# A change to a kernel

A Trainium2 kernel in Tile for eight cores. Each change is traced through the code before it is run; then its result is given, and at the end why.

## The inputs

From the reference program:

~~~python
D_MODEL = 1024
BATCH = 1
SEQ = 512
DEPTH = 2
HEAD_DIM = 64
ROPE_THETA = 10000.0
NORM_EPS = 1e-6
BLOCK = 128
NEG_INF = -1e30
A_Q_HEADS = 8
A_KV_HEADS = 2
A_HALF_WINDOW = 128
B_GROUPS = ((128, 1), (512, 4), (2048, 16))
B_HEADS_PER_GROUP = 4
MOE_GROUPS = 4
EXPERTS_PER_GROUP = 8
N_EXPERTS = MOE_GROUPS * EXPERTS_PER_GROUP
EXPERT_TOP_K = 2
D_EXPERT = 256
MOE_CHUNK = 1024
A_Q_DIM = A_Q_HEADS * HEAD_DIM
A_KV_DIM = A_KV_HEADS * HEAD_DIM
B_DIM = B_HEADS_PER_GROUP * HEAD_DIM
IN_SPLITS = [A_Q_DIM, A_KV_DIM, A_KV_DIM] + [B_DIM] * (3 * len(B_GROUPS)) + [D_MODEL, D_MODEL]
D_IN = sum(IN_SPLITS)
IN_OFFSETS = [int(v) for v in np.cumsum(IN_SPLITS)[:-1]]
kernel_name = 'hybrid_gqa_dilated_hmoe_encoder'
_drawn_inputs = setup_float32
def setup_float32(seed: int = 0) -> dict:
    key = jax.random.key(0)
    ks = jax.random.split(key, 16)
    f32 = jnp.float32
    nrm = lambda k, shape, scale: jax.random.normal(k, shape, f32) * scale
    return {
        'x': jax.random.normal(ks[0], (BATCH, SEQ, D_MODEL), f32),
        'attn_norm_g': 1.0 + nrm(ks[1], (DEPTH, D_MODEL), 0.01),
        'w_in': nrm(ks[2], (DEPTH, D_MODEL, D_IN), D_MODEL ** -0.5),
        'a_sink': nrm(ks[3], (DEPTH, A_Q_HEADS), 0.5),
        'w_branch_a': nrm(ks[4], (DEPTH, A_Q_DIM, D_MODEL), A_Q_DIM ** -0.5),
        'w_branch_b': nrm(ks[5], (DEPTH, B_DIM, D_MODEL), B_DIM ** -0.5),
        'w_out': nrm(ks[6], (DEPTH, D_MODEL, D_MODEL), D_MODEL ** -0.5),
        'ffn_norm_g': 1.0 + nrm(ks[7], (DEPTH, D_MODEL), 0.01),
        'w_router_group': nrm(ks[8], (DEPTH, D_MODEL, MOE_GROUPS), D_MODEL ** -0.5),
        'b_router_group': nrm(ks[9], (DEPTH, MOE_GROUPS), 0.01),
        'w_router_expert': nrm(ks[10], (DEPTH, D_MODEL, N_EXPERTS), D_MODEL ** -0.5),
        'b_router_expert': nrm(ks[11], (DEPTH, N_EXPERTS), 0.01),
        'w_exp_gate': nrm(ks[12], (DEPTH, N_EXPERTS, D_MODEL, D_EXPERT), D_MODEL ** -0.5),
        'w_exp_up': nrm(ks[13], (DEPTH, N_EXPERTS, D_MODEL, D_EXPERT), D_MODEL ** -0.5),
        'w_exp_down': nrm(ks[14], (DEPTH, N_EXPERTS, D_EXPERT, D_MODEL), D_EXPERT ** -0.5),
        'final_norm_g': 1.0 + nrm(ks[15], (D_MODEL,), 0.01),
    }
def setup_float32(seed=0):
    import zlib
    import numpy as np
    out = dict(_drawn_inputs(seed))
    spreads = {}
    factors = {'attn_norm_g': 3.298,
     'a_sink': 64.0,
     'b_router_expert': 2.694,
     'final_norm_g': 32.805,
     'b_router_group': 6.032}
    for name, (base, spread) in spreads.items():
        noise = np.random.default_rng([zlib.crc32(name.encode()), seed]).standard_normal(out[name].shape)
        drawn = base * np.exp(spread * noise) if base else spread * noise
        out[name] = __import__('jax').numpy.asarray(drawn.astype(out[name].dtype))
    for name, factor in factors.items():
        out[name] = (out[name] * factor).astype(out[name].dtype)
    return out
def setup_inputs():
    return {k: jnp.asarray(v).astype(jnp.bfloat16) for k, v in setup_float32(0).items()}
~~~

## The kernel

This version passes the check below. Parts that the changes do not touch are left out, as marked.

~~~python
import numpy as np
import ml_dtypes
import concourse.bass as bass
from concourse import mybir
AX = ("core_a", "core_b", "hbm")
F32 = mybir.dt.float32
F32R = mybir.dt.float32r
F16 = mybir.dt.float16
BF16 = mybir.dt.bfloat16
ALU = mybir.AluOpType
ACT = mybir.ActivationFunctionType
X = mybir.AxisListType.X
G8 = [list(range(8))]
T = 512
D = 1024
EPS = 1e-6
CAP = 64
def input_shard_spec():
    return {
        "x": (None, None, AX),
        "attn_norm_g": (None, AX),
        "a_sink": (None, AX),
# ... lines 23 to 31 left out
def _constants():
# ... lines 33 to 41 left out
    cos = np.tile(np.cos(ang).astype(np.float32), (4, 1))
    sin = np.tile(np.sin(ang).astype(np.float32), (4, 1))
    f32 = np.concatenate([ident, rot, cos, sin], axis=1)
    NEG = -1e30
# ... lines 46 to 52 left out
    m0 = [np.where(np.abs(tk - (4 * q + r)) <= 64, 0.0, NEG) for r in range(4)]
    b16 = np.concatenate([ident, mask_a[:, 128:384], mask_a[:, 0:256], mask_a, m1, m2], axis=1).astype(bf)
    m0 = np.stack(m0, axis=1).astype(bf)
    ustrict = (np.arange(128)[:, None] < np.arange(128)[None, :]).astype(np.float32)
    iota = np.tile(np.arange(64, dtype=np.float32)[None, :], (128, 1))
    f16 = np.concatenate([ident, ustrict, np.ones((128, 128), np.float32), iota], axis=1).astype(np.float16)
    return f32, b16, m0, f16
def kernel(tc, ins, outs):
# ... lines 61 to 64 left out
    d_b16 = nc.inline_tensor(c_b16, name="cst_b16")
    d_m0 = nc.inline_tensor(c_m0, name="cst_m0")
    d_f16 = nc.inline_tensor(c_f16, name="cst_f16")
    with tc.sbuf_pool(name="cst", bufs=1) as cp, tc.sbuf_pool(name="wts", bufs=1) as wp, \
            tc.sbuf_pool(name="act", bufs=1) as ap, tc.sbuf_pool(name="tmp", bufs=2) as tp, \
            tc.psum_pool(name="ps", bufs=1) as pp:
        def bank(i, name, shape=(128, 512), dt=F32):
            return pp.tile(list(shape), dt, name=name, tag=f"b{i}", bufs=1)
        xin = cp.tile([128, 4, 128], BF16, name="xin")
        nc.sync.dma_start(out=xin[:], in_=ins["x"][0].rearrange("(i p) d -> p i d", p=128))
        cb = cp.tile([128, 1280], BF16, name="cb")
        nc.scalar.dma_start(out=cb[:, 0:128], in_=d_b16[:, 0:128])
        gl = cp.tile([5, 128], BF16, name="gl")
        nc.scalar.dma_start(out=gl[0:2, :], in_=ins["attn_norm_g"][:, :])
        nc.scalar.dma_start(out=gl[2:4, :], in_=ins["ffn_norm_g"][:, :])
        nc.scalar.dma_start(out=gl[4:5, :], in_=ins["final_norm_g"][:].rearrange("(o n) -> o n", o=1))
        cf = cp.tile([128, 1280], F32, name="cf")
        nc.scalar.dma_start(out=cf[:, 0:256], in_=d_f32[:, 0:256])
        c16 = cp.tile([128, 448], F16, name="c16")
        gb = cp.tile([128, 128], BF16, name="gb")
        pid_s = nc.sync.partition_id()
        pid_p = nc.tensor.partition_id()
        pid_v = nc.vector.partition_id()
        head_s = nc.sync.snap(pid_s // 2)
        kv_s = nc.sync.snap(pid_s // 4)
        par_s = nc.sync.snap(pid_s % 2)
        r2_p = nc.tensor.snap((pid_p % 2) * 2)
        r2_v = nc.vector.snap((pid_v % 2) * 2)
        r2_a = nc.scalar.snap((nc.scalar.partition_id() % 2) * 2)
        r2_g = nc.gpsimd.snap((nc.gpsimd.partition_id() % 2) * 2)
        ident_f = cf[:, 0:128]
        ident_b = cb[:, 0:128]
# ... lines 97 to 99 left out
        ident16 = c16[:, 0:128]
# ... lines 101 to 103 left out
        m0 = cp.tile([128, 2, 512], BF16, name="m0")
        W, WA, WB, WO, WR, BR, SK, EG, ED = [], [], [], [], [], [], [], [], []
        gofs = lambda g, t: 768 + g * 768 + t * 256
        def hold(dmas, inst):
            for d in dmas:
                tc.add_manual_dep(d.ins, inst.ins.name, mybir.DependencyInfo(mybir.DependencyClass.Sync, mybir.DependencyReason.DATA),
                                  reason="keeps the DMA queues free for the exchanges before it")
        def load_attn(l):
            first = []
            dma = lambda **kw: first.append(nc.sync.dma_start(**kw))
            wv = ins["w_in"][l].rearrange("(k p) n -> p k n", p=128)
            w = wp.tile([128, 8, 1024], BF16, name=f"win{l}", tag="win", bufs=2)
            sk = wp.tile([128, 1], BF16, name=f"sk{l}")
            dma(out=sk[:], in_=ins["a_sink"][l:l + 1, :].to_broadcast([128, 1]))
            SK.append(sk)
            def piece(dst, src, n=64):
                dma(out=w[:, :, dst:dst + n], in_=wv[:, :, src])
            piece(256, bass.ds(kv_s * 64 + 512, 64))
            piece(320, bass.ds(head_s * 64 + gofs(0, 1), 64))
            piece(0, bass.ds(pid_s * 64, 64))
            piece(64, bass.ds(head_s * 64 + gofs(0, 0), 64))
            if l == 0:
                dma(out=cf[:, 256:1280], in_=d_f32[:, 256:1280])
            piece(128, bass.ds(head_s * 64 + gofs(1, 0), 64))
            piece(192, bass.ds(head_s * 64 + gofs(2, 0), 64))
            piece(384, bass.ds(head_s * 64 + gofs(1, 1), 64))
            piece(448, bass.ds(head_s * 64 + gofs(2, 1), 64))
            piece(512, bass.ds(kv_s * 64 + 640, 64))
            piece(576, bass.ds(head_s * 64 + gofs(0, 2), 64))
            piece(640, bass.ds(head_s * 64 + gofs(1, 2), 64))
            piece(704, bass.ds(head_s * 64 + gofs(2, 2), 64))
            if l == 0:
                dma(out=cb[:, 128:1280], in_=d_b16[:, 128:1280])
                dma(out=m0[:], in_=d_m0[:, bass.ds(par_s * 2, 2), :])
                dma(out=c16[:], in_=d_f16[:, :])
            piece(768, bass.ds(pid_s * 128 + 3072, 128), 128)
            piece(896, bass.ds(pid_s * 128 + 4096, 128), 128)
            W.append(w)
            wa = wp.tile([128, 8, 128], BF16, name=f"wa{l}")
            wb = wp.tile([128, 4, 128], BF16, name=f"wb{l}")
            for hf in (0, 64):
                dma(out=wa[hf:hf + 64], in_=ins["w_branch_a"][l].rearrange("(r p) n -> p r n", p=64))
                dma(out=wb[hf:hf + 64], in_=ins["w_branch_b"][l].rearrange("(r p) n -> p r n", p=64))
            WA.append(wa)
            WB.append(wb)
            wo = wp.tile([128, 8, 128], BF16, name=f"wo{l}")
            dma(out=wo[:], in_=ins["w_out"][l].rearrange("(r p) n -> p r n", p=128))
            WO.append(wo)
            wr = wp.tile([128, 8, 13], BF16, name=f"wr{l}")
            br = wp.tile([128, 13], BF16, name=f"br{l}")
            wg = ins["w_router_group"][l].rearrange("(k p) n -> p k n", p=128)
            we = ins["w_router_expert"][l].rearrange("(k p) n -> p k n", p=128)
            bg, be = ins["b_router_group"], ins["b_router_expert"]
            oth = head_s * 8 + (4 - par_s * 4)
            for dst, n, wsrc, bsrc, o in ((0, 1, wg, bg, head_s), (1, 4, wg, bg, None), (5, 4, we, be, pid_s * 4), (9, 4, we, be, oth)):
                sl = slice(0, n) if o is None else bass.ds(o, n)
                dma(out=wr[:, :, dst:dst + n], in_=wsrc[:, :, sl])
                dma(out=br[:, dst:dst + n], in_=bsrc[l:l + 1, sl].to_broadcast([128, n]))
            WR.append(wr)
            BR.append(br)
            return first
        def load_experts(l, part=None):
            first = []
            dma = lambda **kw: first.append(nc.sync.dma_start(**kw))
            if part != 1:
                eg = [wp.tile([128, 8, 512], BF16, name=f"eg{l}{e}", tag=f"eg{e}") for e in range(4)]
                for e in range(4):
                    dma(out=eg[e][:, :, 0:256], in_=ins["w_exp_gate"][l, e].rearrange("(k p) n -> p k n", p=128))
                    dma(out=eg[e][:, :, 256:512], in_=ins["w_exp_up"][l, e].rearrange("(k p) n -> p k n", p=128))
                EG.append(eg)
            if part != 0:
                ed = [wp.tile([128, 2, 1024], BF16, name=f"ed{l}{e}", tag=f"ed{e}") for e in range(4)]
                for e in range(4):
                    dma(out=ed[e][:], in_=ins["w_exp_down"][l, e].rearrange("(k p) n -> p k n", p=128))
                ED.append(ed)
            return first
        late = load_attn(0)[5:] + load_experts(0, 0)
        late.append(nc.sync.dma_start(out=gb[:], in_=ins["final_norm_g"][:].rearrange("(o n) -> o n", o=1).to_broadcast([128, 128])))
        ones_f = cp.tile([128, 128], F32, name="ones_f")
        nc.vector.memset(ones_f[:], 1.0)
        warm = cp.tile([128, 2], F32, name="warm")
        nc.scalar.activation(warm[:], ones_f[:, 0:2], ACT.Exp)
        ones_r = cp.tile([128, 128], F32R, name="ones_r")
        nc.vector.tensor_copy(out=ones_r[:], in_=ones_f[:])
        mhalf = cp.tile([128, 8], F32, name="mhalf")
        nc.vector.memset(mhalf[:], -0.5)
        gs = cp.tile([128, 5], F32, name="gs")
        gh = cp.tile([128, 5], F32, name="gh")
        xs = cp.tile([128, 512], F32, name="xs")
        xtp = bank(0, "xtp", (128, 512), BF16)
        for i in range(4):
            nc.tensor.transpose(xtp[:, i * 128:(i + 1) * 128], xin[:, i, :], ident_b)
        gtp = bank(1, "gtp", (128, 8), BF16)
        nc.tensor.transpose(gtp[:, 0:5], gl[:], cb[0:5, 0:5])
        nc.vector.tensor_copy(out=gs[:], in_=gtp[:, 0:5])
        nc.vector.tensor_scalar(out=gh[:], in0=gtp[:, 0:5], scalar1=0.5, scalar2=None, op0=ALU.mult)
        rotr = cp.tile([128, 128], F32R, name="rotr")
        nc.gpsimd.tensor_copy(out=rotr[:], in_=cf[:, 128:256])
        kh = cp.tile([128, 2, 256], F32R, name="kh")
        nc.vector.tensor_scalar(out=kh[:].rearrange("p g (a b) -> p (g a) b", a=2), in0=ones_f[:].unsqueeze(1).to_broadcast([128, 4, 128]),
                                scalar1=0.0, scalar2=None, op0=ALU.mult)
        H = (slice(0, 256), slice(256, 512))
        def exchange(pairs):
            with tc.collective(replica_groups=G8, shared_outs=[p[0] for p in pairs], sems=len(pairs)) as cc:
                incs = [cc.remote_dma_broadcast_einops(d, s_, remote_sem=cc.sems[j], **{m: pat}) for j, (d, s_, m, pat) in enumerate(pairs)]
                for j, p in enumerate(pairs):
                    cc.wait_inc(cc.sems[j], incs[j], acquire=[p[0]])
        def gather_of(dst, src):
            return (dst, src, "repeat", "R p f -> S p R f")
        def warm_pe(i, name, src, n):
            wb_ = bank(i, f"wm{name}", (128, src.shape[-1]))
            for _ in range(n):
                last = nc.tensor.matmul(wb_[:], ident_b, src, start=True, stop=True)
            return last
        def publish(ps, scale, xsg, gi, n, name):
            pay = ap.tile([128, 512], F16, name=f"pay{name}", tag="pay")
            pss = tp.tile([128, 16], F16, name=f"pss{name}", tag="pss")
            sq = tp.tile([128, 512], F32R, name=f"sq{name}", tag="sq", bufs=1)
            ssp = bank(7, f"ssp{name}", (128, 8, 2))
            for h in range(2):
                if gi == 4:
                    nc.vector.tensor_tensor(out=xs[:, H[h]], in0=ps[h], in1=xs[:, H[h]], op=ALU.add)
                    xtf = bank(h, f"xtf{h}", (128, 2, 128))
                    for i in range(2):
                        nc.tensor.transpose(xtf[:, i, :], xs[:, h * 256 + i * 128:h * 256 + (i + 1) * 128], ident_f)
                    nc.vector.tensor_tensor(out=pay[:, H[h]].rearrange("p (i d) -> p i d", i=2), in0=xtf[:],
                                            in1=gb[:].unsqueeze(1).to_broadcast([128, 2, 128]), op=ALU.mult)
                elif xsg is None:
                    nc.vector.tensor_scalar(out=pay[:, H[h]], in0=ps[h], scalar1=gs[:, gi:gi + 1], scalar2=None, op0=ALU.mult)
                    nc.vector.tensor_copy(out=xs[:, H[h]], in_=ps[h])
                else:
                    g = (gs if scale == 1.0 else gh)[:, gi:gi + 1]
                    nc.vector.scalar_tensor_tensor(out=pay[:, H[h]], in0=ps[h], scalar=g, in1=xsg[:, H[h]], op0=ALU.mult, op1=ALU.add)
                    nc.vector.scalar_tensor_tensor(out=xs[:, H[h]], in0=ps[h], scalar=scale, in1=xs[:, H[h]], op0=ALU.mult, op1=ALU.add)
                nc.scalar.activation(sq[:, H[h]], ps[h] if xsg is None and gi != 4 else xs[:, H[h]], ACT.Square)
                for i in range(2 * h, 2 * h + 2):
                    nc.tensor.matmul(ssp[:, i, :], sq[:, i * 128:(i + 1) * 128], ones_r[:, 0:2], start=True, stop=True)
            sqr = sq[:].rearrange("d (l r) -> d r l", r=4)
            for i in range(n - 4):
                nc.tensor.matmul(ssp[:, 4 + i, :], sqr[:, i, :], ones_r[:, 0:2], start=True, stop=True)
            nc.vector.tensor_scalar(out=pss[:, 0:n], in0=ssp[:, 0:n, 0], scalar1=1.0 / D, scalar2=None, op0=ALU.mult)
            fin = nc.vector.scalar_tensor_tensor(out=pss[:, n:2 * n], in0=ssp[:, 0:n, 0], scalar=1.0 / D, in1=pss[:, 0:n], op0=ALU.mult, op1=ALU.subtract)
            if gi < 4:
                warm_pe(6, name, pay[:], 4)
            if gi == 0:
                hold(late, fin)
            xg = [ap.tile([128, 8, 256], F16, name=f"xg{name}{h}", tag=f"xg{h}") for h in range(2)]
            sg = tp.tile([128, 8, 2 * n], F16, name=f"sg{name}", tag="sg")
            exchange([gather_of(xg[h][:], pay[:, H[h]]) for h in range(2)] + [gather_of(sg[:], pss[:, 0:2 * n])])
            s2 = tp.tile([128, 16], F32, name=f"s2{name}", tag="ss2")
            nc.vector.tensor_reduce(out=s2[:, 0:2 * n], in_=sg[:].rearrange("p r i -> p i r"), op=ALU.add, axis=X)
            ss = tp.tile([128, 8], F32, name=f"ss{name}", tag="ss")
            nc.vector.scalar_tensor_tensor(out=ss[:, 0:n], in0=s2[:, 0:n], scalar=EPS, in1=s2[:, n:2 * n], op0=ALU.add, op1=ALU.add)
            rt = tp.tile([128, 8], F32, name=f"rt{name}", tag="rt")
            for j in range(0, n, 4):
                nc.gpsimd.tensor_tensor(out=rt[:, j:j + 4], in0=ss[:, j:j + 4], in1=mhalf[:, 0:4], op=ALU.pow)
            return xg, rt
        def pre_scale(gi, name):
            xsg = ap.tile([128, 512], F32, name=f"xsg{name}", tag="xsg")
            nc.scalar.activation(xsg[:], xs[:], ACT.Copy, scale=gs[:, gi:gi + 1])
            return xsg
        def res(apx):
            return apx.rearrange("p (l r) -> p r l", r=4)
        def my_res(apx, eng_r2):
            return res(apx)[:, bass.ds(eng_r2, 2), :]
        src, xsg = [xtp[:, 0:256], xtp[:, 256:512]], None
        for l in range(2):
            w = W[l]
            xg, rt = publish(src, 1.0, xsg, l, 8, f"a{l}")
            xsg = pre_scale(2 + l, f"f{l}")
            tok = lambda k, i: xg[i // 2][:, k, (i % 2) * 128:(i % 2 + 1) * 128]
            def proj_half(ps, col, h):
                for k in range(8):
                    nc.tensor.matmul(ps[:, H[h]], w[:, k, col:col + 128], xg[h][:, k, :], start=(k == 0), stop=(k == 7))
            def proj_res(ps, col):
                for k in range(8):
                    nc.tensor.matmul(ps[:], w[:, k, col:col + 128], xh[:, k].rearrange("p r l -> p (r l)"), start=(k == 0), stop=(k == 7))
            def to_sb(ps, name):
                sb = tp.tile(list(ps.shape), F32R, name=f"sb{name}{l}", tag=f"ropesb{ps.shape[1]}")
                return sb, nc.scalar.copy(sb[:], ps[:])
            def rot(b, sb, name):
                ps2 = bank(b, f"pr{name}{l}", sb.shape)
                nc.tensor.matmul(ps2[:], rotr[:], sb[:], start=True, stop=True)
                return ps2
            xh = ap.tile([128, 8, 2, 128], F16, name=f"xh{l}", tag="ys0")
# ... lines 289 to 294 left out
            proj_half(pj2, 256, 1)
            sb2, cpy = to_sb(pj2, "t2")
            if l:
                hold(load_experts(1), cpy)
            rbp = bank(7, f"rbp{l}")
            dg = tp.tile([128, 4, 128], F32R, name=f"dg{l}", tag="dg", bufs=1)
            nc.vector.tensor_tensor(out=dg[:], in0=ident_f.unsqueeze(1).to_broadcast([128, 4, 128]),
                                    in1=rt[:, 0:4].unsqueeze(2).to_broadcast([128, 4, 128]), op=ALU.mult)
            nc.tensor.matmul(rbp[:], ones_r[:], dg[:].rearrange("p a b -> p (a b)"), start=True, stop=True)
            proj_half(pj0, 0, 1)
            sb0, _ = to_sb(pj0, "t0")
            cr = ap.tile([128, 512], F32, name=f"cr{l}", tag="cr")
            sr = ap.tile([128, 512], F32, name=f"sr{l}", tag="sr")
# ... lines 308 to 314 left out
            rb = ap.tile([128, 512], F32, name=f"rb{l}", tag="rb")
            nc.scalar.copy(rb[:], rbp[:])
            def rope(sb, ps2, name, half):
                n = 256 if half else 512
                a = tp.tile([128, n], F32, name=f"ra{name}{l}", tag="ropea")
                b = tp.tile([128, n], F32, name=f"rbb{name}{l}", tag="ropeb")
                if half:
                    v2 = lambda t: t[:].rearrange("p (r l) -> p r l", r=2)
                    nc.gpsimd.tensor_tensor(out=v2(a), in0=v2(sb), in1=my_res(cr[:], r2_g), op=ALU.mult)
                    nc.vector.tensor_tensor(out=v2(b), in0=v2(ps2), in1=my_res(sr[:], r2_v), op=ALU.mult)
                else:
                    nc.gpsimd.tensor_tensor(out=a[:], in0=sb[:], in1=cr[:], op=ALU.mult)
                    nc.vector.tensor_tensor(out=b[:], in0=ps2[:], in1=sr[:], op=ALU.mult)
                return a, b
            a2, b2 = rope(sb2, pr2, "t2", False)
            a, b = rope(sb0, pr0, "t0", False)
            kf = ap.tile([128, 512], F32R, name=f"kf{l}", tag="kf")
            nc.vector.tensor_tensor(out=kf[:], in0=a2[:], in1=b2[:], op=ALU.add)
            qa = ap.tile([64, 512], F32R, name=f"qa{l}", tag="qa")
            q0 = ap.tile([128, 2, 128], F32R, name=f"q0{l}", tag="q0")
# ... lines 335 to 355 left out
            sk8 = tp.tile([128, 2], F32, name=f"sk8{l}", tag="sk8")
            nc.vector.tensor_scalar(out=sk8[:, 0:1], in0=SK[l][:], scalar1=8.0, scalar2=None, op0=ALU.mult)
            nc.vector.tensor_copy(out=sk8[:, 1:2], in_=SK[l][:])
            st = tp.tile([128, 16], F32, name=f"st{l}", tag="st")
# ... lines 360 to 362 left out
            qh = ap.tile([128, 256], F32R, name=f"qh{l}", tag="qh")
# ... lines 364 to 376 left out
            vn = ap.tile([128, 4, 128], F16, name=f"vn{l}", tag="vn")
            vps = bank(2, f"vps{l}", (128, 4, 128))
            for i in range(4):
                for k in range(8):
                    nc.tensor.matmul(vps[:, i, :], tok(k, i), w[:, k, 512:640], start=(k == 0), stop=(k == 7))
            for i in range(4):
                nc.scalar.activation(vn[:, i, :], vps[:, i, :], ACT.Copy, scale=rt[:, i:i + 1])
            vh = ap.tile([128, 2, 128], F16, name=f"vh{l}", tag="vh")
            vps2 = bank(2, f"vps2{l}", (128, 2, 128))
            for i in range(2):
                for k in range(8):
                    nc.tensor.matmul(vps2[:, i, :], xh[:, k, i, :], w[:, k, 640:768], start=(k == 0), stop=(k == 7))
            for i in range(2):
                nc.scalar.activation(vh[:, i, :], vps2[:, i, :], ACT.Copy, scale=rt[:, 4:8][:, bass.ds(r2_a + i, 1)])
            pa = ap.tile([128, 1280], F16, name=f"pa{l}", tag="pa")
# ... lines 392 to 395 left out
            pb = ap.tile([128, 2, 768], F16, name=f"pb{l}", tag="pb")
            sb_ = [tp.tile([128, 8], F32, name=f"stb{i}{l}", tag=f"stb{i}") for i in range(2)]
            for i in range(2):
                nc.vector.tensor_reduce(out=sb_[i][:, 0:1], in_=s0[i][:], op=ALU.max, axis=X)
                nc.vector.tensor_reduce(out=sb_[i][:, 1:2], in_=sx[i][:].rearrange("p a b -> p (a b)"), op=ALU.max, axis=X)
                nc.vector.tensor_scalar(out=sb_[i][:, 2:3], in0=sb_[i][:, 0:1], scalar1=sb_[i][:, 1:2], scalar2=-0.125, op0=ALU.max, op1=ALU.mult)
                nc.scalar.activation(pb[:, i, 0:512], s0[i][:], ACT.Exp, bias=sb_[i][:, 2:3], scale=0.125, accum_out=sb_[i][:, 3:4])
                nc.scalar.activation(pb[:, i, 512:768], sx[i][:].rearrange("p a b -> p (a b)"), ACT.Exp, bias=sb_[i][:, 2:3], scale=0.125,
                                     accum_out=sb_[i][:, 4:5])
            nc.vector.tensor_add(out=st[:, 8:12], in0=st[:, 8:12], in1=st[:, 12:16])
# ... lines 406 to 408 left out
            pts = ap.tile([128, 10, 128], F16, name=f"pts{l}", tag="pts")
# ... lines 410 to 424 left out
            osa = ap.tile([128, 256], F16, name=f"osa{l}", tag="osa")
            nc.scalar.copy(osa[:], ova[:])
            oga = ap.tile([128, 8, 256], F16, name=f"oga{l}", tag="oga")
# ... lines 428 to 432 left out
            ptb = ap.tile([128, 2, 6, 128], F16, name=f"ptsb{l}", tag="ptsb")
# ... lines 434 to 445 left out
            osb = ap.tile([128, 128], F16, name=f"osb{l}", tag="osb")
            nc.vector.tensor_copy(out=osb[:], in_=ovb[:])
            ogb = ap.tile([128, 8, 128], F16, name=f"ogb{l}", tag="ogb")
            exchange([gather_of(oga[:], osa[:]), gather_of(ogb[:], osb[:])])
            th = []
            for j in range(2):
# ... lines 452 to 455 left out
                gr = tp.tile([128, 512], F32, name=f"gr{l}{j}", tag="ropea")
                nc.vector.tensor_tensor(out=gr[:], in0=gp[:], in1=rb[:], op=ALU.mult)
                t = ap.tile([128, 512], F16, name=f"th{l}{j}", tag=f"th{j}")
# ... lines 459 to 461 left out
            for r in range(8):
                for hf in range(2):
                    p_ = slice(64 * hf, 64 * hf + 64)
                    nc.tensor.matmul(ya[hf][:], WA[l][p_, r, :], oga[p_, r, :], start=(r == 0), stop=(r == 7))
            ma = [ap.tile([128, 256], F16, name=f"ma{h}{l}", tag=f"ma{h}") for h in range(2)]
            for h in range(2):
                nc.vector.scalar_tensor_tensor(out=ma[h][:], in0=th[0][:, H[h]], scalar=1.0, in1=ya[h][:], op0=ALU.add, op1=ALU.mult)
            yb = [bank(5 + hf, f"yb{hf}{l}", (128, 2, 128)) for hf in range(2)]
            for par in range(2):
# ... lines 471 to 475 left out
            ms = [ap.tile([128, 256], F16, name=f"ms{h}{l}", tag=f"ms{h}") for h in range(2)]
            for h in range(2):
                mb = tp.tile([128, 256], F16, name=f"mb{h}{l}", tag="mb")
# ... lines 479 to 481 left out
                nc.vector.tensor_add(out=ms[h][:], in0=ma[h][:], in1=mb[:])
            warm_pe(3, f"m{l}", ms[0][:], 14)
            mg = [ap.tile([128, 8, 256], F16, name=f"mg{h}{l}", tag=f"mg{h}") for h in range(2)]
            exchange([gather_of(mg[h][:], ms[h][:]) for h in range(2)])
            xop = [bank(h, f"xop{h}{l}", (128, 256)) for h in range(2)]
            for h in range(2):
                for r in range(8):
                    nc.tensor.matmul(xop[h][:], WO[l][:, r, :], mg[h][:, r, :], start=(r == 0), stop=(r == 7))
            xg, rt = publish([t[:] for t in xop], 0.5, xsg, 2 + l, 4, f"f{l}")
            if l == 0:
                xsg = pre_scale(1, "a1")
            tok = lambda k, i: xg[i // 2][:, k, (i % 2) * 128:(i % 2 + 1) * 128]
            lp = bank(0, f"lp{l}", (128, 4, 13))
            xt = [ap.tile([128, 2, 1024], F16, name=f"xt{h}{l}", tag=f"mg{h}") for h in range(2)]
# ... lines 496 to 502 left out
            warm_pe(7, f"r{l}", xg[1][:, 0:2, :].rearrange("p a b -> p (a b)"), 8)
            bc4 = lambda a_, n_: a_.unsqueeze(2).to_broadcast([128, 4, n_])
            lg = tp.tile([128, 4, 13], F32, name=f"lg{l}", tag="lg")
            lgm = nc.vector.tensor_tensor(out=lg[:], in0=lp[:], in1=bc4(rt[:, 0:4], 13), op=ALU.mult)
            if l == 0:
                hold(load_experts(0, 1) + load_attn(1), lgm)
            nc.vector.tensor_tensor(out=lg[:], in0=lg[:], in1=BR[l][:].unsqueeze(1).to_broadcast([128, 4, 13]), op=ALU.add)
            sm = tp.tile([128, 8, 4], F32, name=f"sm{l}", tag="sm")
            gm, t1, gsum, kk, ch, t2 = (sm[:, j, :] for j in range(6))
            nc.vector.tensor_reduce(out=t1, in_=lg[:, :, 5:13], op=ALU.max, axis=X)
            em = tp.tile([128, 4, 8], F32, name=f"em{l}", tag="em")
# ... lines 514 to 518 left out
            sel = tp.tile([128, 4, 4], F16, name=f"sel{l}", tag="sel")
# ... lines 520 to 527 left out
            pm = tp.tile([128, 4, 4], F16, name=f"pm{l}", tag="pm")
            nc.vector.tensor_scalar(out=pm[:], in0=sel[:], scalar1=-4096.0, scalar2=4096.0, op0=ALU.mult, op1=ALU.add)
            nc.vector.tensor_tensor(out=pm[:], in0=pm[:], in1=pos[:, 0:4, :], op=ALU.add)
            dd = tp.tile([128, 4, 14], F32, name=f"dd{l}", tag="dd")
            ex = tp.tile([128, 4, 14], F32, name=f"ex{l}", tag="ex")
            cnt = tp.tile([1, 2], F32, name=f"cnt{l}", tag="cnt")
            cnti = tp.tile([1, 2], mybir.dt.int32, name=f"cnti{l}", tag="cnti")
            cw = tp.tile([128, 4, 5], F16, name=f"cw{l}", tag="cw")
            def weights():
                nc.vector.tensor_tensor(out=dd[:, :, 5:13], in0=lg[:, :, 5:13], in1=bc4(t1, 8), op=ALU.subtract)
                nc.vector.tensor_tensor(out=dd[:, :, 0:5], in0=lg[:, :, 0:5], in1=bc4(gm, 5), op=ALU.subtract)
                nc.vector.tensor_tensor(out=dd[:, :, 13], in0=t2, in1=t1, op=ALU.subtract)
                nc.scalar.activation(ex[:], dd[:], ACT.Exp)
                nc.vector.tensor_scalar(out=cw[:, :, 4], in0=rt[:, 0:4], scalar1=0.5, scalar2=None, op0=ALU.mult)
                nc.vector.tensor_reduce(out=cnt[:, 0:1], in_=pos[0:1, 4, :], op=ALU.max, axis=X)
                nc.vector.tensor_copy(out=cnti[:, 0:1], in_=cnt[:, 0:1])
                nc.vector.tensor_reduce(out=gsum, in_=ex[:, :, 1:5], op=ALU.add, axis=X)
                nc.vector.scalar_tensor_tensor(out=kk, in0=ex[:, :, 13], scalar=1.0, in1=gsum, op0=ALU.add, op1=ALU.mult)
                nc.vector.reciprocal(out=kk, in_=kk)
                nc.vector.tensor_tensor(out=cw[:, :, 0:4], in0=ex[:, :, 5:9], in1=bc4(kk, 4), op=ALU.mult)
            sl_ = ap.tile([128, 4, 4, 64], F16, name=f"S{l}", tag="qa")
            hs = ap.tile([128, 8, 256], F16, name=f"hs{l}", tag="sr")
            sT = ap.tile([128, 2, 512], F16, name=f"sT{l}", tag="kf")
            zs = ap.tile([128, 2, 256], F16, name=f"zs{l}", tag="zs")
            zT = ap.tile([128, 2, 2, 128], F16, name=f"zT{l}", tag="zT")
            ye = ap.tile([128, 2, 1024], F16, name=f"ye{l}", tag="cr")
            ys = [ap.tile([128, 8, 256], F16, name=f"ys{h}{l}", tag=f"ys{h}") for h in range(2)]
            def expert_slots(v, more):
# ... lines 556 to 571 left out
                cs = tp.tile([128, 2, 2], F32, name=f"cs{v}", tag="cs")
# ... lines 573 to 587 left out
                for p in range(2):
# ... lines 589 to 593 left out
                    t = tp.tile([128, 256], F16, name=f"zt_{v}{p}", tag="zth")
                    nc.scalar.activation(t[:], gu[:, 0:256], ACT.Tanh, scale=cs[:, p, 0:1])
                    z1 = tp.tile([128, 256], F32, name=f"z1{v}{p}", tag="z1")
                    nc.vector.scalar_tensor_tensor(out=z1[:], in0=t[:], scalar=1.0, in1=gu[:, 0:256], op0=ALU.add, op1=ALU.mult)
                    nc.vector.scalar_tensor_tensor(out=zs[:, p, :], in0=z1[:], scalar=cs[:, p, 1:2], in1=gu[:, 256:512], op0=ALU.mult, op1=ALU.mult)
                for p in range(2):
                    ztp = bank(6 + p, f"ztp{v}{p}", (128, 2, 128), F16)
                    for f in range(2):
                        nc.tensor.transpose(ztp[:, f, :], zs[:, p, f * 128:(f + 1) * 128], ident16)
                    nc.vector.tensor_copy(out=zT[:, p], in_=ztp[:])
                    for dh in range(2):
# ... lines 605 to 611 left out
                        else:
                            nc.vector.tensor_copy(out=ye[:, p, 0:512], in_=yps[:])
            def scatter(v, h, more):
                for dp in range(4):
                    yp = bank(((3, 4, 6, 7), (0, 1, 2, 5))[h][dp], f"yp{v}{h}{dp}", (128, 2, 256))
                    for d2 in range(2):
                        d = 2 * dp + d2
                        for p in range(2):
                            nc.tensor.matmul(yp[:, d2, :], ye[:, p, d * 128:(d + 1) * 128], sT[:, p, H[h]], start=(p == 0), stop=(p == 1))
                    o = ys[h][:, 2 * dp:2 * dp + 2, :]
                    if more:
                        nc.vector.tensor_tensor(out=o, in0=yp[:], in1=o, op=ALU.add)
                    elif dp % 2:
                        nc.scalar.copy(o, yp[:])
                    else:
                        nc.vector.tensor_copy(out=o, in_=yp[:])
# ... lines 628 to 646 left out
            yr = [ap.tile([128, 8, 256], F16, name=f"yr{h}{l}", tag=("oga", "ptsb")[h]) for h in range(2)]
            for h in range(2):
                scatter(f"{l}", h, False)
                with tc.If(many > CAP, preferred_fallthrough_block=False):
                    nc.vector.tensor_tensor(out=flat(ys[h]), in0=flat(ys[h]), in1=spill[h], op=ALU.add)
            exchange([(yr[h][:], ys[h][:], "rearrange", "R p S f -> S p R f") for h in range(2)])
            warm_pe(6, f"y{l}", ys[1][:, 6:8, :].rearrange("p a b -> p (a b)"), 4)
            ysum = [bank(3 + h, f"ysum{h}{l}", (128, 256)) for h in range(2)]
            for h in range(2):
                for r in range(8):
                    nc.tensor.matmul(ysum[h][:], ident16, yr[h][:, r, :], start=(r == 0), stop=(r == 7))
            src = [t[:] for t in ysum]
        xg, rt = publish(src, 1.0, None, 4, 4, "z")
        for i in range(4):
            ot = ap.tile([128, 8, 128], BF16, name=f"ot{i}", tag=("mg0", "mg1", "ys0", "ys1")[i])
# ... lines 662 to 668 left out
~~~

## The check

Each version is built for the chip and then run in the instruction-level simulator with its race detector on. The run must end, and the outputs must be finite and agree with the reference within bounds. A version can fail by a data race, a semaphore race, a deadlock, NaN or inf, wrong values, a read of memory that it has not written, or a refusal by the build. The simulator fills memory that was never written with NaN and refuses most reads of bytes that still belong to an earlier tile. Tile gives a tile its slot at its first write; tiles of one tag take their slots in the order in which the code first writes them, while other ready work may be reordered; a deadlock over slots is found when the kernel is built. The race detector takes semaphore waits and drains, with what follows from them, as order. Queue order serves between TensorE's matmuls and transposes, except in the row-tile case below; on another engine it does not order a compute instruction's write after an earlier compute instruction's read, whatever the distance. It also counts as data races, when nothing orders them, two engines on one PSUM bank and 32-partition quadrant, reads included; two matmuls from different row tiles of one tiling mode into one bank and quadrant; and two Pool instructions in which different Q7 cores both read or both write the same 16 partitions, the cores being counted from each operand's start partition. A wait on an engine's compute instruction covers its earlier compute instructions. Most reads of SBUF or PSUM bytes last written under another tensor's name are refused, padding included.

## Change 1, to the kernel above

~~~diff
--- before.py
+++ after.py
@@ -73,12 +73,12 @@
         xin = cp.tile([128, 4, 128], BF16, name="xin")
         nc.sync.dma_start(out=xin[:], in_=ins["x"][0].rearrange("(i p) d -> p i d", p=128))
         cb = cp.tile([128, 1280], BF16, name="cb")
-        nc.scalar.dma_start(out=cb[:, 0:128], in_=d_b16[:, 0:128])
         gl = cp.tile([5, 128], BF16, name="gl")
         nc.scalar.dma_start(out=gl[0:2, :], in_=ins["attn_norm_g"][:, :])
         nc.scalar.dma_start(out=gl[2:4, :], in_=ins["ffn_norm_g"][:, :])
         nc.scalar.dma_start(out=gl[4:5, :], in_=ins["final_norm_g"][:].rearrange("(o n) -> o n", o=1))
         cf = cp.tile([128, 1280], F32, name="cf")
+        nc.scalar.dma_start(out=cb[:, 0:128], in_=d_b16[:, 0:128])
         nc.scalar.dma_start(out=cf[:, 0:256], in_=d_f32[:, 0:256])
         c16 = cp.tile([128, 448], F16, name="c16")
         gb = cp.tile([128, 128], BF16, name="gb")
@@ -128,14 +128,16 @@
             piece(192, bass.ds(head_s * 64 + gofs(2, 0), 64))
             piece(384, bass.ds(head_s * 64 + gofs(1, 1), 64))
             piece(448, bass.ds(head_s * 64 + gofs(2, 1), 64))
+            if l == 0:
+                dma(out=cb[:, 128:1280], in_=d_b16[:, 128:1280])
+                dma(out=m0[:], in_=d_m0[:, bass.ds(par_s * 2, 2), :])
             piece(512, bass.ds(kv_s * 64 + 640, 64))
             piece(576, bass.ds(head_s * 64 + gofs(0, 2), 64))
             piece(640, bass.ds(head_s * 64 + gofs(1, 2), 64))
             piece(704, bass.ds(head_s * 64 + gofs(2, 2), 64))
             if l == 0:
-                dma(out=cb[:, 128:1280], in_=d_b16[:, 128:1280])
-                dma(out=m0[:], in_=d_m0[:, bass.ds(par_s * 2, 2), :])
                 dma(out=c16[:], in_=d_f16[:, :])
+            qkv = len(first)
             piece(768, bass.ds(pid_s * 128 + 3072, 128), 128)
             piece(896, bass.ds(pid_s * 128 + 4096, 128), 128)
             W.append(w)
@@ -161,23 +163,21 @@
                 dma(out=br[:, dst:dst + n], in_=bsrc[l:l + 1, sl].to_broadcast([128, n]))
             WR.append(wr)
             BR.append(br)
-            return first
-        def load_experts(l, part=None):
-            first = []
-            dma = lambda **kw: first.append(nc.sync.dma_start(**kw))
-            if part != 1:
-                eg = [wp.tile([128, 8, 512], BF16, name=f"eg{l}{e}", tag=f"eg{e}") for e in range(4)]
-                for e in range(4):
-                    dma(out=eg[e][:, :, 0:256], in_=ins["w_exp_gate"][l, e].rearrange("(k p) n -> p k n", p=128))
-                    dma(out=eg[e][:, :, 256:512], in_=ins["w_exp_up"][l, e].rearrange("(k p) n -> p k n", p=128))
-                EG.append(eg)
-            if part != 0:
-                ed = [wp.tile([128, 2, 1024], BF16, name=f"ed{l}{e}", tag=f"ed{e}") for e in range(4)]
-                for e in range(4):
-                    dma(out=ed[e][:], in_=ins["w_exp_down"][l, e].rearrange("(k p) n -> p k n", p=128))
-                ED.append(ed)
-            return first
-        late = load_attn(0)[5:] + load_experts(0, 0)
+            return first[:qkv], first[qkv:]
+        def load_experts(l):
+            gu, down = [], []
+            EG.append([wp.tile([128, 8, 512], BF16, name=f"eg{l}{e}", tag=f"eg{e}") for e in range(4)])
+            ED.append([wp.tile([128, 2, 1024], BF16, name=f"ed{l}{e}", tag=f"ed{e}") for e in range(4)])
+            for e in range(4):
+                gu.append(lambda e=e: nc.sync.dma_start(out=EG[l][e][:, :, 0:256], in_=ins["w_exp_gate"][l, e].rearrange("(k p) n -> p k n", p=128)))
+                gu.append(lambda e=e: nc.sync.dma_start(out=EG[l][e][:, :, 256:512], in_=ins["w_exp_up"][l, e].rearrange("(k p) n -> p k n", p=128)))
+                down.append(lambda e=e: nc.sync.dma_start(out=ED[l][e][:], in_=ins["w_exp_down"][l, e].rearrange("(k p) n -> p k n", p=128)))
+            return gu, down
+        def start(loads):
+            return [f() for f in loads]
+        early, late = load_attn(0)
+        gu0, down0 = load_experts(0)
+        late = early[5:] + late + start(gu0[:4])
         late.append(nc.sync.dma_start(out=gb[:], in_=ins["final_norm_g"][:].rearrange("(o n) -> o n", o=1).to_broadcast([128, 128])))
         ones_f = cp.tile([128, 128], F32, name="ones_f")
         nc.vector.memset(ones_f[:], 1.0)
@@ -190,9 +190,9 @@
         gs = cp.tile([128, 5], F32, name="gs")
         gh = cp.tile([128, 5], F32, name="gh")
         xs = cp.tile([128, 512], F32, name="xs")
-        xtp = bank(0, "xtp", (128, 512), BF16)
+        xtp = [bank(2 * h, f"xtp{h}", (128, 256), BF16) for h in range(2)]
         for i in range(4):
-            nc.tensor.transpose(xtp[:, i * 128:(i + 1) * 128], xin[:, i, :], ident_b)
+            nc.tensor.transpose(xtp[i // 2][:, (i % 2) * 128:(i % 2 + 1) * 128], xin[:, i, :], ident_b)
         gtp = bank(1, "gtp", (128, 8), BF16)
         nc.tensor.transpose(gtp[:, 0:5], gl[:], cb[0:5, 0:5])
         nc.vector.tensor_copy(out=gs[:], in_=gtp[:, 0:5])
@@ -215,48 +215,63 @@
             for _ in range(n):
                 last = nc.tensor.matmul(wb_[:], ident_b, src, start=True, stop=True)
             return last
-        def publish(ps, scale, xsg, gi, n, name):
+        def publish(src, scale, xsg, gi, n, name):
             pay = ap.tile([128, 512], F16, name=f"pay{name}", tag="pay")
             pss = tp.tile([128, 16], F16, name=f"pss{name}", tag="pss")
             sq = tp.tile([128, 512], F32R, name=f"sq{name}", tag="sq", bufs=1)
             ssp = bank(7, f"ssp{name}", (128, 8, 2))
+            xg = [ap.tile([128, 8, 256], F16, name=f"xg{name}{h}", tag=f"xg{h}") for h in range(2)]
+            def partial(sl, out_hi, out_lo):
+                fin = nc.vector.tensor_scalar(out=out_hi, in0=ssp[:, sl, 0], scalar1=1.0 / D, scalar2=None, op0=ALU.mult)
+                nc.vector.scalar_tensor_tensor(out=out_lo, in0=ssp[:, sl, 0], scalar=1.0 / D, in1=out_hi, op0=ALU.mult, op1=ALU.subtract)
+                return fin
             for h in range(2):
+                ps = src(h)
                 if gi == 4:
-                    nc.vector.tensor_tensor(out=xs[:, H[h]], in0=ps[h], in1=xs[:, H[h]], op=ALU.add)
+                    nc.vector.tensor_tensor(out=xs[:, H[h]], in0=ps, in1=xs[:, H[h]], op=ALU.add)
                     xtf = bank(h, f"xtf{h}", (128, 2, 128))
                     for i in range(2):
                         nc.tensor.transpose(xtf[:, i, :], xs[:, h * 256 + i * 128:h * 256 + (i + 1) * 128], ident_f)
                     nc.vector.tensor_tensor(out=pay[:, H[h]].rearrange("p (i d) -> p i d", i=2), in0=xtf[:],
                                             in1=gb[:].unsqueeze(1).to_broadcast([128, 2, 128]), op=ALU.mult)
                 elif xsg is None:
-                    nc.vector.tensor_scalar(out=pay[:, H[h]], in0=ps[h], scalar1=gs[:, gi:gi + 1], scalar2=None, op0=ALU.mult)
-                    nc.vector.tensor_copy(out=xs[:, H[h]], in_=ps[h])
+                    nc.vector.tensor_scalar(out=pay[:, H[h]], in0=ps, scalar1=gs[:, gi:gi + 1], scalar2=None, op0=ALU.mult)
+                    nc.vector.tensor_copy(out=xs[:, H[h]], in_=ps)
                 else:
                     g = (gs if scale == 1.0 else gh)[:, gi:gi + 1]
-                    nc.vector.scalar_tensor_tensor(out=pay[:, H[h]], in0=ps[h], scalar=g, in1=xsg[:, H[h]], op0=ALU.mult, op1=ALU.add)
-                    nc.vector.scalar_tensor_tensor(out=xs[:, H[h]], in0=ps[h], scalar=scale, in1=xs[:, H[h]], op0=ALU.mult, op1=ALU.add)
-                nc.scalar.activation(sq[:, H[h]], ps[h] if xsg is None and gi != 4 else xs[:, H[h]], ACT.Square)
+                    nc.vector.scalar_tensor_tensor(out=pay[:, H[h]], in0=ps, scalar=g, in1=xsg[:, H[h]], op0=ALU.mult, op1=ALU.add)
+                    nc.vector.scalar_tensor_tensor(out=xs[:, H[h]], in0=ps, scalar=scale, in1=xs[:, H[h]], op0=ALU.mult, op1=ALU.add)
+                nc.scalar.activation(sq[:, H[h]], xs[:, H[h]], ACT.Square)
                 for i in range(2 * h, 2 * h + 2):
                     nc.tensor.matmul(ssp[:, i, :], sq[:, i * 128:(i + 1) * 128], ones_r[:, 0:2], start=True, stop=True)
+                if gi == 4:
+                    partial(slice(2 * h, 2 * h + 2), pss[:, 4 * h:4 * h + 2], pss[:, 4 * h + 2:4 * h + 4])
+            s2 = tp.tile([128, 16], F32, name=f"s2{name}", tag="ss2")
+            ss = tp.tile([128, 8], F32, name=f"ss{name}", tag="ss")
+            rt = tp.tile([128, 8], F32, name=f"rt{name}", tag="rt")
+            def inv_rms(sg, o, m):
+                nc.vector.tensor_reduce(out=s2[:, 2 * o:2 * o + 2 * m], in_=sg[:].rearrange("p r i -> p i r"), op=ALU.add, axis=X)
+                nc.vector.scalar_tensor_tensor(out=ss[:, o:o + m], in0=s2[:, 2 * o:2 * o + m], scalar=EPS, in1=s2[:, 2 * o + m:2 * o + 2 * m],
+                                               op0=ALU.add, op1=ALU.add)
+                for j in range(o, o + m, 4):
+                    e = min(j + 4, o + m)
+                    nc.gpsimd.tensor_tensor(out=rt[:, j:e], in0=ss[:, j:e], in1=mhalf[:, j:e], op=ALU.pow)
+            if gi == 4:
+                sg = [tp.tile([128, 8, 4], F16, name=f"sg{name}{h}", tag=f"sgz{h}", bufs=1) for h in range(2)]
+                exchange([p for h in range(2) for p in (gather_of(xg[h][:], pay[:, H[h]]), gather_of(sg[h][:], pss[:, 4 * h:4 * h + 4]))])
+                for h in range(2):
+                    inv_rms(sg[h], 2 * h, 2)
+                return xg, rt
             sqr = sq[:].rearrange("d (l r) -> d r l", r=4)
             for i in range(n - 4):
                 nc.tensor.matmul(ssp[:, 4 + i, :], sqr[:, i, :], ones_r[:, 0:2], start=True, stop=True)
-            nc.vector.tensor_scalar(out=pss[:, 0:n], in0=ssp[:, 0:n, 0], scalar1=1.0 / D, scalar2=None, op0=ALU.mult)
-            fin = nc.vector.scalar_tensor_tensor(out=pss[:, n:2 * n], in0=ssp[:, 0:n, 0], scalar=1.0 / D, in1=pss[:, 0:n], op0=ALU.mult, op1=ALU.subtract)
-            if gi < 4:
-                warm_pe(6, name, pay[:], 4)
+            fin = partial(slice(0, n), pss[:, 0:n], pss[:, n:2 * n])
             if gi == 0:
                 hold(late, fin)
-            xg = [ap.tile([128, 8, 256], F16, name=f"xg{name}{h}", tag=f"xg{h}") for h in range(2)]
+                warm_pe(6, name, pay[:], 4)
             sg = tp.tile([128, 8, 2 * n], F16, name=f"sg{name}", tag="sg")
             exchange([gather_of(xg[h][:], pay[:, H[h]]) for h in range(2)] + [gather_of(sg[:], pss[:, 0:2 * n])])
-            s2 = tp.tile([128, 16], F32, name=f"s2{name}", tag="ss2")
-            nc.vector.tensor_reduce(out=s2[:, 0:2 * n], in_=sg[:].rearrange("p r i -> p i r"), op=ALU.add, axis=X)
-            ss = tp.tile([128, 8], F32, name=f"ss{name}", tag="ss")
-            nc.vector.scalar_tensor_tensor(out=ss[:, 0:n], in0=s2[:, 0:n], scalar=EPS, in1=s2[:, n:2 * n], op0=ALU.add, op1=ALU.add)
-            rt = tp.tile([128, 8], F32, name=f"rt{name}", tag="rt")
-            for j in range(0, n, 4):
-                nc.gpsimd.tensor_tensor(out=rt[:, j:j + 4], in0=ss[:, j:j + 4], in1=mhalf[:, 0:4], op=ALU.pow)
+            inv_rms(sg, 0, n)
             return xg, rt
         def pre_scale(gi, name):
             xsg = ap.tile([128, 512], F32, name=f"xsg{name}", tag="xsg")
@@ -266,7 +281,7 @@
             return apx.rearrange("p (l r) -> p r l", r=4)
         def my_res(apx, eng_r2):
             return res(apx)[:, bass.ds(eng_r2, 2), :]
-        src, xsg = [xtp[:, 0:256], xtp[:, 256:512]], None
+        src, xsg = lambda h: xtp[h][:], None
         for l in range(2):
             w = W[l]
             xg, rt = publish(src, 1.0, xsg, l, 8, f"a{l}")
@@ -295,7 +310,8 @@
             proj_half(pj2, 256, 1)
             sb2, cpy = to_sb(pj2, "t2")
             if l:
-                hold(load_experts(1), cpy)
+                gu1, down1 = load_experts(1)
+                hold(late + start(gu1), cpy)
             rbp = bank(7, f"rbp{l}")
             dg = tp.tile([128, 4, 128], F32R, name=f"dg{l}", tag="dg", bufs=1)
             nc.vector.tensor_tensor(out=dg[:], in0=ident_f.unsqueeze(1).to_broadcast([128, 4, 128]),
@@ -379,15 +395,13 @@
             for i in range(4):
                 for k in range(8):
                     nc.tensor.matmul(vps[:, i, :], tok(k, i), w[:, k, 512:640], start=(k == 0), stop=(k == 7))
-            for i in range(4):
-                nc.scalar.activation(vn[:, i, :], vps[:, i, :], ACT.Copy, scale=rt[:, i:i + 1])
+            nc.gpsimd.tensor_tensor(out=vn[:], in0=vps[:], in1=rt[:, 0:4].unsqueeze(2).to_broadcast([128, 4, 128]), op=ALU.mult)
             vh = ap.tile([128, 2, 128], F16, name=f"vh{l}", tag="vh")
             vps2 = bank(2, f"vps2{l}", (128, 2, 128))
             for i in range(2):
                 for k in range(8):
                     nc.tensor.matmul(vps2[:, i, :], xh[:, k, i, :], w[:, k, 640:768], start=(k == 0), stop=(k == 7))
-            for i in range(2):
-                nc.scalar.activation(vh[:, i, :], vps2[:, i, :], ACT.Copy, scale=rt[:, 4:8][:, bass.ds(r2_a + i, 1)])
+            nc.gpsimd.tensor_tensor(out=vh[:], in0=vps2[:], in1=rt[:, 4:8][:, bass.ds(r2_g, 2)].unsqueeze(2).to_broadcast([128, 2, 128]), op=ALU.mult)
             pa = ap.tile([128, 1280], F16, name=f"pa{l}", tag="pa")
             blk = ((0, 0, 256, sa03[:, 0:256]), (3, 256, 256, sa03[:, 256:512]), (1, 512, 384, sam[0][:]), (2, 896, 384, sam[1][:]))
             for j, (i, o, n, s_) in enumerate(blk):
@@ -462,7 +476,9 @@
             for r in range(8):
                 for hf in range(2):
                     p_ = slice(64 * hf, 64 * hf + 64)
-                    nc.tensor.matmul(ya[hf][:], WA[l][p_, r, :], oga[p_, r, :], start=(r == 0), stop=(r == 7))
+                    yam = nc.tensor.matmul(ya[hf][:], WA[l][p_, r, :], oga[p_, r, :], start=(r == 0), stop=(r == 7))
+                if l == 0 and r == 0:
+                    hold(start(gu0[4:6]), yam)
             ma = [ap.tile([128, 256], F16, name=f"ma{h}{l}", tag=f"ma{h}") for h in range(2)]
             for h in range(2):
                 nc.vector.scalar_tensor_tensor(out=ma[h][:], in0=th[0][:, H[h]], scalar=1.0, in1=ya[h][:], op0=ALU.add, op1=ALU.mult)
@@ -483,11 +499,12 @@
             warm_pe(3, f"m{l}", ms[0][:], 14)
             mg = [ap.tile([128, 8, 256], F16, name=f"mg{h}{l}", tag=f"mg{h}") for h in range(2)]
             exchange([gather_of(mg[h][:], ms[h][:]) for h in range(2)])
-            xop = [bank(h, f"xop{h}{l}", (128, 256)) for h in range(2)]
-            for h in range(2):
+            def out_proj(h):
+                xop = bank(h, f"xop{h}{l}", (128, 256))
                 for r in range(8):
-                    nc.tensor.matmul(xop[h][:], WO[l][:, r, :], mg[h][:, r, :], start=(r == 0), stop=(r == 7))
-            xg, rt = publish([t[:] for t in xop], 0.5, xsg, 2 + l, 4, f"f{l}")
+                    nc.tensor.matmul(xop[:], WO[l][:, r, :], mg[h][:, r, :], start=(r == 0), stop=(r == 7))
+                return xop[:]
+            xg, rt = publish(out_proj, 0.5, xsg, 2 + l, 4, f"f{l}")
             if l == 0:
                 xsg = pre_scale(1, "a1")
             tok = lambda k, i: xg[i // 2][:, k, (i % 2) * 128:(i % 2 + 1) * 128]
@@ -500,12 +517,16 @@
                 nc.scalar.copy(xt[i // 2][:, i % 2, :], tps[:].rearrange("p a b -> p (a b)"))
                 for k in range(8):
                     nc.tensor.matmul(lp[:, i, :], tok(k, i), WR[l][:, k, :], start=(k == 0), stop=(k == 7))
-            warm_pe(7, f"r{l}", xg[1][:, 0:2, :].rearrange("p a b -> p (a b)"), 8)
+            warm_pe(7, f"r{l}", xg[1][:, 0:2, :].rearrange("p a b -> p (a b)"), 7)
             bc4 = lambda a_, n_: a_.unsqueeze(2).to_broadcast([128, 4, n_])
             lg = tp.tile([128, 4, 13], F32, name=f"lg{l}", tag="lg")
             lgm = nc.vector.tensor_tensor(out=lg[:], in0=lp[:], in1=bc4(rt[:, 0:4], 13), op=ALU.mult)
             if l == 0:
-                hold(load_experts(0, 1) + load_attn(1), lgm)
+                hold(start(gu0[6:] + down0), lgm)
+                early, late = load_attn(1)
+                hold(early, lgm)
+            else:
+                hold(start(down1), lgm)
             nc.vector.tensor_tensor(out=lg[:], in0=lg[:], in1=BR[l][:].unsqueeze(1).to_broadcast([128, 4, 13]), op=ALU.add)
             sm = tp.tile([128, 8, 4], F32, name=f"sm{l}", tag="sm")
             gm, t1, gsum, kk, ch, t2 = (sm[:, j, :] for j in range(6))
@@ -596,7 +617,6 @@
                     z1 = tp.tile([128, 256], F32, name=f"z1{v}{p}", tag="z1")
                     nc.vector.scalar_tensor_tensor(out=z1[:], in0=t[:], scalar=1.0, in1=gu[:, 0:256], op0=ALU.add, op1=ALU.mult)
                     nc.vector.scalar_tensor_tensor(out=zs[:, p, :], in0=z1[:], scalar=cs[:, p, 1:2], in1=gu[:, 256:512], op0=ALU.mult, op1=ALU.mult)
-                for p in range(2):
                     ztp = bank(6 + p, f"ztp{v}{p}", (128, 2, 128), F16)
                     for f in range(2):
                         nc.tensor.transpose(ztp[:, f, :], zs[:, p, f * 128:(f + 1) * 128], ident16)
@@ -648,14 +668,14 @@
             for h in range(2):
                 scatter(f"{l}", h, False)
                 with tc.If(many > CAP, preferred_fallthrough_block=False):
-                    nc.vector.tensor_tensor(out=flat(ys[h]), in0=flat(ys[h]), in1=spill[h], op=ALU.add)
+                    nc.gpsimd.tensor_tensor(out=flat(ys[h]), in0=flat(ys[h]), in1=spill[h], op=ALU.add)
             exchange([(yr[h][:], ys[h][:], "rearrange", "R p S f -> S p R f") for h in range(2)])
-            warm_pe(6, f"y{l}", ys[1][:, 6:8, :].rearrange("p a b -> p (a b)"), 4)
-            ysum = [bank(3 + h, f"ysum{h}{l}", (128, 256)) for h in range(2)]
-            for h in range(2):
+            warm_pe(6, f"y{l}", ys[1][:, 6:8, :].rearrange("p a b -> p (a b)"), 3)
+            def src(h):
+                ysum = bank(3 + h, f"ysum{h}{l}", (128, 256))
                 for r in range(8):
-                    nc.tensor.matmul(ysum[h][:], ident16, yr[h][:, r, :], start=(r == 0), stop=(r == 7))
-            src = [t[:] for t in ysum]
+                    nc.tensor.matmul(ysum[:], ident16, yr[h][:, r, :], start=(r == 0), stop=(r == 7))
+                return ysum[:]
         xg, rt = publish(src, 1.0, None, 4, 4, "z")
         for i in range(4):
             ot = ap.tile([128, 8, 128], BF16, name=f"ot{i}", tag=("mg0", "mg1", "ys0", "ys1")[i])
~~~

### Trace

1. The hunks, in the diff's order.
   - The `cb[:, 0:128]` load moves behind the three `gl` loads on the scalar queue.
   - In `load_attn`, `cb[:, 128:1280]` and `m0` load four pieces earlier, and the return is split at `qkv`.
   - `load_experts` now returns deferred DMAs, issued by `start`.
   - `xtp` becomes two tiles in banks 0 and 2.
   - `publish` takes a callable, adds `partial` and `inv_rms`, uses tags `sgz0`/`sgz1`, and squares `xs` always.
   - `hold` calls move: `late` and `gu1` at `cpy`, `gu0[4:6]` at `yam`, and `gu0[6:]` + `down0`, `early` and `down1` at `lgm`.
   - `vn` and `vh` are scaled by `nc.gpsimd.tensor_tensor` from `vps` and `vps2` (bank 2).
   - `out_proj(h)` and `src(h)` create banks 0/1 and 3/4 lazily; warm counts shrink.
   - The two `p` loops in `expert_slots` are merged.
   - The spill add moves from vector to gpsimd.

2. Reordered loads. Does a reader of `ident_b` run before its DMA? The transposes into `xtp[i // 2]` read `cb[:, 0:128]`, which is written above them in the code under the same tile name, so Tile's dependency tracking makes them wait. `cb[0:5, 0:5]` lies in the same columns. Only arrival time differs.

3. `early[5:]`: which loads escape the hold? For l = 0, `first` holds sk (0), piece 256 (1), piece 320 (2), piece 0 (3), piece 64 (4), and the `cf` load (5). Index 5 onward is held, as in the old `[5:]`, and `late` adds the rest. `qkv` is counted after `c16`, so the two gate pieces 768 and 896 and the branch, out and router weights form `late`. No load is lost between `first[:qkv]` and `first[qkv:]`.

4. Deferred experts. Layer 0's `gu` has 8 entries: `[:4]` starts experts 0 and 1, `[4:6]` expert 2, `[6:]` expert 3; `down0` has 4. All eight gate/up and four down loads are written ahead of `expert_slots`. `e=e` binds each expert, and `l` is the parameter of that call. Layer 1 runs `start(gu1)` whole and `down1` at its `lgm`, also before its experts. The tag order eg0..eg3 is layer 0, then layer 1, so every read follows a load of its own tile.

5. Does holding layer 1's `late` on layer 1's `cpy` close a cycle? `cpy` copies `pj2`, whose printed half uses `w[:, k, 256:384]`. Those columns come from pieces 256, 320, 384 and 448, all in `early`. `late` writes columns 768 and up, `wa`, `wb`, `wo`, `wr` and `br`, none an operand of that projection. `early` waits on layer 0's `lgm`, which needs only layer 0's data. The printed edges do not return to their start.

6. `xtp`. Each tile is 256 BF16 columns = 512 bytes, within a 2 KiB bank. i = 0 writes `xtp[0]` columns 0:128, i = 1 columns 128:256; i = 3 writes `xtp[1]` columns 128:256. `gtp` sits in bank 1. No two tiles share a bank, and the vector readers of banks 0 and 2 follow by Tile's waits.

7. `publish` with gi = 4. h = 0: `partial(slice(0, 2), pss[:, 0:2], pss[:, 2:4])`; h = 1: `slice(2, 4)`, `pss[:, 4:6]`, `pss[:, 6:8]`. The gathers send `pss[:, 0:4]` and `pss[:, 4:8]`, eight columns written, eight read. `inv_rms(sg[1], 2, 2)` writes `s2[:, 4:8]`, adds `s2[:, 4:6]` and `s2[:, 6:8]`, and raises `ss[:, 2:4]` with `mhalf[:, 2:4]`. For n = 8, j = 0 and 4 give `mhalf[:, 0:4]` and `mhalf[:, 4:8]`, all eight columns memset. The sums are right.

8. Square of `xs`. For gi = 0 the copy `xs[:, H[h]] <- ps` precedes it, and `xs` is F32 while `ps` is BF16, so the value is the same and no unwritten byte is read.

9. Late closures. Layer 0's `src` runs inside layer 1's first `publish`. There `yr` still names layer 0's list, because layer 1 assigns it only near its end; the values are right. `l` is by then 1, so the tile name reads `ysum{h}1`, and the final call repeats it. Whether the builder objects to a repeated tile name is not shown, so nothing rests on it. `out_proj` is called within its own layer with its own `mg`.

10. The value scaling. Old lines: `nc.scalar.activation(vn[:, i, :], vps[:, i, :], ACT.Copy, scale=rt[:, i:i + 1])`, four of them, and two for `vh`. New line: `nc.gpsimd.tensor_tensor(out=vn[:], in0=vps[:], in1=rt[:, 0:4].unsqueeze(2).to_broadcast([128, 4, 128]), op=ALU.mult)`.
    - Shapes: `vn` is [128, 4, 128], `vps` the same, and the broadcast of `rt` [128, 4] also gives [128, 4, 128]. Numerically it equals the four activations.
    - Where does `in0` live? `vps = bank(2, f"vps{l}", (128, 4, 128))`, and `bank` returns `pp.tile(...)` from `tc.psum_pool(name="ps", bufs=1)`. At 4 × 128 × 4 = 2048 bytes it fills one PSUM bank.
    - Can this engine read it? The Trainium skill's PSUM page states that GpSimd has no PSUM read or write port, and that any GpSimd op with a PSUM operand fails the compiler's verifier with "GPSIMD Instructions cannot access PSUM".
    - Could Tile reroute it? Only `nc.any` leaves the engine open; here `nc.gpsimd` names it.
    - The `vh` line repeats it with `vps2`, [128, 2, 128], also `bank(2, ...)`. Its `rt` slice uses `r2_g`, the right engine's register, so that index is legal; the PSUM input is not.

11. Other gpsimd work. The `pow` in `inv_rms` reads `ss` and `mhalf` from SBUF pools: legal. The spill add uses `flat(ys[h])`, an `ap` tile, and `spill[h]`, defined in left-out lines; its memory cannot be checked here.

12. Merged `p` loop. `ztp` uses banks 6 and 7, one per p; `zs[:, p, :]` is written just above its transpose, and `zT[:, p]` by a vector copy. Which banks `gu` and `yps` take stands in left-out lines, so no claim is made on that interleaving.

13. Weighing. The load, hold, statistics and closure changes hold up on the printed lines. The two gpsimd multiplies with `vps` and `vps2` as `in0` are unconditional, occur in both layers, and are illegal on every schedule. They are met while the kernel is being built, before any run could show a race or a value. The forecast is a refusal by the build.

Verdict before the run: the build refuses it (chance of passing: 2 in 100).

### Result

The version was refused by the build.

~~~text
ValueError: I-427 (InstTensorTensor): ins[0], tensor 'vps0_394', is in PSUM, which the Pool engine (nc.gpsimd) cannot read or write, and the compiler refuses it. Issue this instruction on nc.vector or nc.scalar, or give it a tensor in SBUF
~~~

## Trying a fix

Step 10 found this fault. The message's `vps0_394` is layer 0's `vps`, the `bank(2, ...)` tile passed as `in0` to `nc.gpsimd.tensor_tensor`. The `vh` line repeats the slip with `vps2`. Both single multiplies move to `nc.vector`, and `r2_g` becomes `r2_v`.

~~~diff
--- before.py
+++ after.py
@@ -396,5 +396,5 @@
                 for k in range(8):
                     nc.tensor.matmul(vps[:, i, :], tok(k, i), w[:, k, 512:640], start=(k == 0), stop=(k == 7))
-            nc.gpsimd.tensor_tensor(out=vn[:], in0=vps[:], in1=rt[:, 0:4].unsqueeze(2).to_broadcast([128, 4, 128]), op=ALU.mult)
+            nc.vector.tensor_tensor(out=vn[:], in0=vps[:], in1=rt[:, 0:4].unsqueeze(2).to_broadcast([128, 4, 128]), op=ALU.mult)
             vh = ap.tile([128, 2, 128], F16, name=f"vh{l}", tag="vh")
             vps2 = bank(2, f"vps2{l}", (128, 2, 128))
@@ -402,5 +402,5 @@
                 for k in range(8):
                     nc.tensor.matmul(vps2[:, i, :], xh[:, k, i, :], w[:, k, 640:768], start=(k == 0), stop=(k == 7))
-            nc.gpsimd.tensor_tensor(out=vh[:], in0=vps2[:], in1=rt[:, 4:8][:, bass.ds(r2_g, 2)].unsqueeze(2).to_broadcast([128, 2, 128]), op=ALU.mult)
+            nc.vector.tensor_tensor(out=vh[:], in0=vps2[:], in1=rt[:, 4:8][:, bass.ds(r2_v, 2)].unsqueeze(2).to_broadcast([128, 2, 128]), op=ALU.mult)
             pa = ap.tile([128, 1280], F16, name=f"pa{l}", tag="pa")
             blk = ((0, 0, 256, sa03[:, 0:256]), (3, 256, 256, sa03[:, 256:512]), (1, 512, 384, sam[0][:]), (2, 896, 384, sam[1][:]))
~~~

The Vector engine may read PSUM, and each multiply has only one PSUM input, with `rt` in SBUF. The index register now belongs to the engine that uses it, and no tile grows. The refusal may have hidden another fault: layer 1's `late` loads, written before layer 0's `tc.If`, are held on a `cpy` behind it, and the memory of `spill[h]` is not printed. A pass is likelier than not. Chance of passing: 73 in 100.

The patched version passed the check.

The pass confirms that the two PSUM inputs were what stopped the build, and that neither the loads held across `tc.If` nor the gpsimd spill add fails the check; the version was not run on a chip. The patch cures the fault and adds no order of its own. It gives up running the two multiplies on Pool but keeps one instruction for each; `nc.scalar` could also read both tiles. No other hunk was tested alone.

## Why change 1 failed

The rule comes from the message and from the Trainium skill's PSUM page alike: Pool can neither read nor write PSUM, and the compiler refuses such an instruction, whatever its order or values. Before the change, the reads of `vps` and `vps2` were legal because ScalarE activations made them; Vector may read PSUM too.

On a chip. The build refuses this version, so no program exists and nothing reaches a chip.

The trace in hindsight. The forecast was right, by the true cause. Step 10 decided it: it followed `vps` to `tc.psum_pool`, noted that only `nc.any` leaves the engine open, and applied the PSUM rule.

Step 5 has one false detail. Columns 256:384 come from pieces 256 and 320 alone, each 64 columns wide; pieces 384 and 448 fill columns 384:512, which that projection does not read. Pieces 256 and 320 are both in `early`, so the step's conclusion stands.

Step 9 left repeated tile names open and rested nothing on them; the patched version keeps those closures, so they do not stop the check. Steps 11 and 12 stopped at left-out lines (`spill`, `gu`, `yps`); both edits also stand in the patched version.

To carry over. When a change moves an instruction to `nc.gpsimd`, trace every operand to the pool that allocated it; an input or an output in PSUM makes the build refuse the kernel.
